# A change to a kernel

A Trainium2 kernel in Tile. Each change is traced through the code before it is run; then its result is given, and at the end why.

## The inputs

From the reference program:

~~~python
D_MODEL = 1024
BATCH = 1
SEQ = 512
DEPTH = 1
CHUNK = 64
Q_BLOCK = 128
N_HEADS_A = 4
HEAD_DIM_A = 128
D_QK_A = 2 * N_HEADS_A * HEAD_DIM_A
D_V_A = 2 * N_HEADS_A * HEAD_DIM_A
D_CONV = D_MODEL
CONV_WIDTH = 3
N_BUCKETS = 32
MAX_DISTANCE = 128
N_GROUPS = 4
EXPERTS_PER_GROUP = 8
N_EXPERTS = N_GROUPS * EXPERTS_PER_GROUP
TOP_K = 2
D_EXPERT = 512
MOE_BLOCK = 512
LN_EPS = 1e-5
RMS_EPS = 1e-6
DEEPNORM_ALPHA = (2.0 * DEPTH) ** 0.25
DEEPNORM_BETA = (8.0 * DEPTH) ** -0.25
N_IN = 2 * D_QK_A + D_V_A + 3 * D_CONV + 2 * D_MODEL
SPLITS = (D_QK_A, 2 * D_QK_A, 2 * D_QK_A + D_V_A,
          2 * D_QK_A + D_V_A + D_CONV, 2 * D_QK_A + D_V_A + 2 * D_CONV,
          2 * D_QK_A + D_V_A + 3 * D_CONV, 2 * D_QK_A + D_V_A + 3 * D_CONV + D_MODEL)
kernel_name = 'hybrid_diffattn_shortconv_hiermoe_deepnorm'
~~~

The reference program's inputs, by name, type and shape:

~~~text
x: float32 [1, 512, 1024]
ln_in_g: float32 [1024]
ln_in_b: float32 [1024]
w_in: float32 [1, 1024, 8192]
b_gate: float32 [1, 2, 1024]
lambda_q: float32 [1, 2, 128]
lambda_k: float32 [1, 2, 128]
subln_g: float32 [1, 256]
rel_bias: float32 [32, 4]
conv_w: float32 [1, 3, 1, 1024]
w_a_proj: float32 [1, 1024, 1024]
w_b_proj: float32 [1, 1024, 1024]
w_o: float32 [1, 1024, 1024]
ln1_g: float32 [1, 1024]
ln1_b: float32 [1, 1024]
w_group: float32 [1, 1024, 4]
b_group: float32 [1, 4]
w_sub: float32 [1, 4, 1024, 8]
b_sub: float32 [1, 4, 8]
w_gate_e: float32 [1, 32, 1024, 512]
w_up_e: float32 [1, 32, 1024, 512]
w_down_e: float32 [1, 32, 512, 1024]
ln2_g: float32 [1, 1024]
ln2_b: float32 [1, 1024]
~~~

## The kernel

This version passes the check below. Parts that the changes do not touch are left out, as marked.

~~~python
from contextlib import ExitStack
import numpy as np
import concourse.bass as bass
import concourse.tile as tile
from concourse import mybir
from concourse._compat import with_exitstack
from concourse.masks import make_identity
F32 = mybir.dt.float32
F32R = mybir.dt.float32r
BF = mybir.dt.bfloat16
I32 = mybir.dt.int32
AF = mybir.ActivationFunctionType
OP = mybir.AluOpType
AX = mybir.AxisListType
PE, ACT, DVE = mybir.EngineType.PE, mybir.EngineType.Activation, mybir.EngineType.DVE
PSUM = bass.MemoryType.PSUM
DRAM = bass.MemoryType.DRAM
S, D = 512, 1024
NT = S // 128
KC = D // 128
H = 4
NE, DE = 32, 512
ALPHA = 2.0 ** 0.25
# ... lines 24 to 26 left out
NPAGE = 22
NDIFF = 640
@with_exitstack
def block(ctx: ExitStack, tc, a, out, dump=None, stop=None):
    nc = tc.nc
    ctx.enter_context(tc.manual_schedule())
    pages = ctx.enter_context(tc.tile_pool(name="pages", bufs=NPAGE))
    small = ctx.enter_context(tc.tile_pool(name="small", bufs=1))
    work = ctx.enter_context(tc.tile_pool(name="work", bufs=2))
# ... lines 36 to 68 stand in the diff
    w_in = rows_of(a["w_in"][0])
    relb = small.tile([32, H], F32, name="relb")
    setup = page("setup")
# ... lines 72 to 77 left out
    def gb_load(name, g, b):
        t = page(name, (1, 2, D))
        nc.scalar.dma_start(t[:, 0], g)
        nc.scalar.dma_start(t[:, 1], b)
        return t
    gb_in = gb_load("gbr_in", *(a[n].rearrange("(o d) -> o d", o=1) for n in ("ln_in_g", "ln_in_b")))
    nc.scalar.dma_start(prm[0:16], a["b_gate"][0].rearrange("g (k p) -> (g k) p", p=128))
    nc.scalar.dma_start(prm[16:40], a["conv_w"][0].rearrange("w o (k p) -> (w o k) p", p=128))
# ... lines 86 to 97 stand in the diff
    class Unit:
        def __init__(self, src, name):
            self.src, self.name = src, name
        def load(self):
            self.raw = page("raw_" + self.name, (128, KC, 256))
            nc.sync.dma_start(self.raw, self.src)
# ... lines 104 to 116 left out
    wa, wb, wo = rows_of(a["w_a_proj"][0]), rows_of(a["w_b_proj"][0]), rows_of(a["w_o"][0])
# ... lines 118 to 134 left out
    class Experts:
        def __init__(self):
            self.free, self.next, self.tiles = 0, 0, {e: [] for e in range(NE)}
            up = lambda n: a[n][0].rearrange("e (k p) f -> e p k f", p=128)
            self.g, self.u, self.d = up("w_gate_e"), up("w_up_e"), up("w_down_e")
# ... lines 140 to 155 left out
    experts = Experts()
    ident = small.tile([128, 128], F32, name="ident")
    make_identity(nc, ident)
# ... lines 159 to 164 stand in the diff
    ps_pv = mix.enter_context(tc.tile_pool(name="ps_pv", bufs=1, space=PSUM))
    def load_gb(rows, name, pool, tag):
        pg = page(name, (128, 2, D))
        for j in range(2):
            for c in range(2):
                ps = pool.tile([128, 512], F32, name=tag)
                nc.tensor.matmul(ps, ones[0:1, :], rows[:, j, c * 512:(c + 1) * 512])
                nc.scalar.copy(pg[:, j, c * 512:(c + 1) * 512], ps)
        return pg[:, 0], pg[:, 1]
    g_in, b_in = load_gb(gb_in, "gb_in", ps_tp, "tp")
# ... lines 175 to 180 left out
    ps = ps_tp.tile([128, 512], F32, name="tp")
# ... lines 182 to 188 left out
    nc.vector.tensor_sub(lam2[:, 2:3], lam2[:, 1:2], lam2[:, 0:1])
    nc.vector.tensor_scalar(lam2[:, 3:4], lam2[:, 2:3], -LAM_INIT, None, op0=OP.add)
    nlam = small.tile([128, 1], F32, name="nlam")
# ... lines 192 to 197 stand in the diff
    utl = lambda k: UTL[k // 4][:, k % 4, :]
    def transpose_split(src, dst_h, dst_l, tt):
        for i in range(2):
            ps = ps_tp.tile([128, 512], F32, name="tp")
# ... lines 202 to 209 left out
    def tok_group(unit, lh, ll, tt, dst):
        ps = ps_mm.tile([128, 512], F32, name="mm")
        o = ps[:, 0:256]
        sl = slice(tt * 128, (tt + 1) * 128)
        for k in range(KC):
            nc.tensor.matmul(o, lh(k)[:, sl], unit.hi[:, k], start=(k == 0), stop=False)
            nc.tensor.matmul(o, ll(k)[:, sl], unit.hi[:, k], start=False, stop=False)
            nc.tensor.matmul(o, lh(k)[:, sl], unit.lo[:, k], start=False, stop=(k == KC - 1))
        dst(o)
# ... lines 219 to 237 stand in the diff
    prep(3, 3)
    v_group(0, 3)
    v_group(1, 2)
    v_group(1, 3)
    BT = page("bias_t", (128, H, 512))
    nc.vector.tensor_copy(relb_b, relb.unsqueeze(2).to_broadcast([32, H, 128]))
    def bias_tile(h):
        ps = ps_lg.tile([128, 2, 512], F32, name="lg")
        nc.tensor.matmul(ps[:, 0], relb_b[:, h], onehot[:, 0:512])
        nc.tensor.matmul(ps[:, 1, 0:128], relb_b[:, h], onehot[:, 512:640])
        bv = page(f"bv{h}", (128, 1024))
        nc.scalar.copy(bv[:, 0:640], ps.rearrange("p a b -> p (a b)")[:, 0:640])
        scr = dram.tile([128, NDIFF + 1], F32, name=f"scr{h}")
        nc.scalar.dma_start(scr[:, 0:NDIFF], bv[:, 0:NDIFF])
        skew = scr.rearrange("p c -> (p c)")[127:127 + 128 * NDIFF].rearrange("(p c) -> p c", c=NDIFF)
# ... lines 253 to 268 stand in the diff
            p = P[:, m, 0:W]
            nc.vector.scalar_tensor_tensor(p, lg[:, m, 0:W], SCALE, BT[:, h, 512 - W:512],
                                           op0=OP.mult, op1=OP.add)
# ... lines 272 to 277 stand in the diff
        nc.vector.scalar_tensor_tensor(P[:, 0, 0:W], P[:, 1, 0:W], sm[:, 5:6], P[:, 0, 0:W],
                                       op0=OP.mult, op1=OP.add)
        yield
# ... lines 281 to 306 stand in the diff
        def __init__(self):
            self.todo, self.run = [], []
        def step(self):
# ... lines 310 to 317 left out
    def col_group(unit, c, xh, xl, dst):
        ps = ps_mm.tile([128, 512], F32, name="mm")
        sl = slice(c * 128, (c + 1) * 128)
# ... lines 321 to 326 left out
    for tt in range(NT):
# ... lines 328 to 332 left out
    ui = 3
    for tt in range(NT):
# ... lines 335 to 337 left out
    ui = 4
    for h in range(H):
        qk[h] = page(f"qk{h}", (128, 4, 512))
        for kind in range(2):
# ... lines 342 to 348 left out
            ui += 1
        behind.todo += [(h, qb) for qb in range(NT)]
    if dump:
# ... lines 352 to 359 stand in the diff
            col_group(units[ui], c, uth, utl,
                      lambda o: nc.scalar.activation(m(k), o, AF.Sigmoid, bias=pcol[:, k:k + 1]))
            if c == 0:
                prep(ui + 3, ui + 2)
            behind.step()
        ui += 1
    while behind.run or behind.todo:
# ... lines 367 to 373 stand in the diff
            col_group(units[ui], c, oth, otl, lambda o: nc.vector.tensor_mul(m(k), o, m(k)))
# ... lines 375 to 384 stand in the diff
            nc.scalar.copy(T[:, c], o)
        def after_ch(c, o):
            k = 2 * j + c
# ... lines 388 to 395 left out
        def after_cb(c, o):
# ... lines 397 to 399 left out
            nc.scalar.copy(czh(k), y)
            nc.vector.tensor_sub(czl(k), y, czh(k).bitcast(F32))
        for fn in (after_cc, after_ch, after_cb):
            for c in range(2):
                col_group(units[ui], c, uth, utl, lambda o: fn(c, o))
# ... lines 405 to 414 stand in the diff
        for c in range(2):
            k = 2 * j + c
            col_group(units[ui], c, uth, utl,
# ... lines 418 to 421 left out
        for c in range(2):
            k = 2 * j + c
            def after_yb(o):
                nc.vector.tensor_mul(sb[c], o, sb[c])
                nc.vector.tensor_add(m(k), m(k), sb[c])
                nc.scalar.copy(mth(k), m(k))
                nc.vector.tensor_sub(mtl(k), m(k), mth(k).bitcast(F32))
            col_group(units[ui], c, czh, czl, after_yb)
            if c == 0:
                prep(ui + 3, ui + 2)
# ... lines 432 to 443 stand in the diff
                prep(ui + 4, ui + 3 if j else ui + 2)
            o_group(ui, j, tt)
        ui += 1
    prep(NU, NU)
    experts.load(5)
    iota1 = small.tile([128, 64], F32, name="iota1")
    nc.gpsimd.iota(iota1, pattern=[[1, 64]], base=1, channel_multiplier=0,
                   allow_small_or_imprecise_dtypes=True)
    desc = small.tile([128, NE], F32, name="desc")
    nc.gpsimd.iota(desc, pattern=[[-1, NE]], base=NE, channel_multiplier=0,
                   allow_small_or_imprecise_dtypes=True)
    tri = small.tile([128, 128], BF, name="tri")
    onesb = small.tile([128, 128], BF, name="onesb")
    nc.gpsimd.memset(onesb, 1.0)
    nc.gpsimd.affine_select(out=tri, in_=onesb, pattern=[[1, 128]], compare_op=OP.is_gt, fill=0.0,
                            base=0, channel_multiplier=-1)
# ... lines 460 to 485 stand in the diff
    RK = small.tile([128, NT, NE], F32, name="rk")
    G = small.tile([128, NT, NE], F32, name="g")
# ... lines 488 to 497 stand in the diff
            for k in range(4):
# ... lines 499 to 514 stand in the diff
        nc.vector.reduce_max(col(0), L[:, 0:4], axis=AX.X)
        nc.vector.tensor_scalar(col(1), col(0), -1.0, None, op0=OP.mult)
        nc.scalar.activation(t4, L[:, 0:4], AF.Exp, bias=col(1), accum_out=col(2))
        nc.vector.scalar_tensor_tensor(no, L[:, 0:4], col(0), desc[:, 0:4], op0=OP.is_equal, op1=OP.mult)
        nc.vector.reduce_max(col(3), no, axis=AX.X)
# ... lines 520 to 526 stand in the diff
        for i in range(2):
            nc.vector.reduce_max(col(4 + i), ms, axis=AX.X)
            nc.vector.scalar_tensor_tensor(ky, ms, col(4 + i), desc, op0=OP.is_equal, op1=OP.mult)
            nc.vector.reduce_max(col(6 + i), ky, axis=AX.X)
# ... lines 531 to 538 stand in the diff
        nc.tensor.matmul(rk[:, 0:NE], tri, mem, start=(tt == 0), stop=True)
        if tt == NT - 1:
# ... lines 541 to 549 stand in the diff
        nc.vector.reciprocal(col(11), col(10))
# ... lines 551 to 573 stand in the diff
    ps_cb = ctx.enter_context(tc.tile_pool(name="ps_cb", bufs=2, space=PSUM))
    ps_mi = ctx.enter_context(tc.tile_pool(name="ps_mi", bufs=1, space=PSUM))
    GU = [ps_gu.tile([128, 2, 2, 128], F32, name=f"gu{i}") for i in range(2)]
    Y = ps_y.tile([128, 4, 256], F32, name="y")
    for t in (*GU, Y):
# ... lines 579 to 586 stand in the diff
                                    op=OP.is_equal)
        for tt in range(NT):
            nc.vector.tensor_tensor(SG[:, tt], S_[:, tt].bitcast(F32),
                                    G[:, tt, 4 * g:4 * g + 4].unsqueeze(2).to_broadcast([128, 4, 64]),
                                    op=OP.mult)
        XG = page(f"xg{g}", (128, KC, 256))
        for k in range(KC):
            if k % 2 == 0:
                ps = ps_cb.tile([128, 512], F32, name="cb")
            o = ps[:, (k % 2) * 256:(k % 2) * 256 + 256]
            sl = slice(k * 128, (k + 1) * 128)
            for tt in range(NT):
                nc.tensor.matmul(o, part(XH, tt)[:, sl], S_[:, tt], start=(tt == 0), stop=False)
                nc.tensor.matmul(o, part(XL, tt)[:, sl], S_[:, tt], start=False, stop=(tt == NT - 1))
            if k % 2:
                (nc.scalar.copy if k % 4 == 1 else nc.vector.tensor_copy)(
                    XG[:, k - 1:k + 1], ps.rearrange("p (k s) -> p k s", k=2))
# ... lines 604 to 663 stand in the diff
        nc.scalar.copy(YS[:, 0], Y)
        nc.vector.tensor_sub(YS[:, 1], Y, YS[:, 0].bitcast(F32))
        return YS
    def combine(ST, YS):
        for tt in range(NT):
            for hf in range(2):
                ps = ps_cb.tile([128, 512], F32, name="cb")
                for c in range(2):
                    for i in range(2):
                        nc.tensor.matmul(ps[:, c * 256:(c + 1) * 256],
                                         ST[:, 2 * hf + c, tt * 128:(tt + 1) * 128], YS[:, i, 2 * hf + c],
                                         start=(i == 0), stop=(i == 1))
                o = u(tt)[:, hf * 512:(hf + 1) * 512]
                nc.vector.tensor_add(o, o, ps)
                yield
    def advance(gen, n):
# ... lines 680 to 782 stand in the diff
            for i in range(4):
                t = page(f"lw{i}", (128, 2, 2, DE))
                nc.sync.dma_start(t[:, :, 0], experts.g[bass.ds(ev, 1), :, 2 * i:2 * i + 2])
                nc.sync.dma_start(t[:, :, 1], experts.u[bass.ds(ev, 1), :, 2 * i:2 * i + 2])
                pg.append(t)
            for i in range(2):
# ... lines 789 to 795 stand in the diff
            nc.vector.reduce_sum(gs, le, axis=AX.X)
            for tt in range(NT):
                F = page(f"lx{tt}")
                xt = F[:, 0:1024].rearrange("p (k s) -> p k s", k=KC)
                h = F[:, 1024:1536]
                ht = F[:, 1536:2048].rearrange("p (f s) -> p f s", f=4)
                for i in range(2):
                    ps = ps_cb.tile([128, 512], F32, name="cb")
                    for k in range(4):
                        sl = slice((4 * i + k) * 128, (4 * i + k + 1) * 128)
# ... lines 806 to 810 left out
                    ps = ps_cb.tile([128, 512], F32, name="cb")
# ... lines 812 to 818 left out
                ps = ps_mi.tile([128, 512], F32, name="mi")
# ... lines 820 to 822 left out
                for hf in range(2):
                    ps = ps_cb.tile([128, 512], F32, name="cb")
                    for f in range(4):
                        nc.tensor.matmul(ps, ht[:, f], pg[4 + f // 2][:, f % 2, hf * 512:(hf + 1) * 512],
                                         start=(f == 0), stop=(f == 3))
                    o = u(tt)[:, hf * 512:(hf + 1) * 512]
# ... lines 829 to 835 stand in the diff
    n = np.abs(rel)
    nf = np.maximum(n, 1).astype(np.float32)
# ... lines 838 to 854 left out
~~~

## The check

Each version is built for the chip and then run in the instruction-level simulator with its race detector on. The run must end, and the outputs must be finite and agree with the reference within bounds. A version can fail by a data race, a semaphore race, a deadlock, NaN or inf, wrong values, a read of memory that it has not written, or a refusal by the build. The simulator fills memory that was never written with NaN and refuses most reads of bytes that still belong to an earlier tile. Tile gives a tile its slot at its first write; tiles of one tag take their slots in the order in which the code first writes them, while other ready work may be reordered; a deadlock over slots is found when the kernel is built.

## Change 1, to the kernel above

~~~diff
--- before.py
+++ after.py
@@ -36,33 +36,44 @@
     dram = ctx.enter_context(tc.tile_pool(name="dram", bufs=1, space=DRAM))
     def page(name, shape=(128, 2048), dt=F32):
         return pages.tile(list(shape), dt, name=name, tag="pg")
+    class Late:
+        def __init__(self, name, dt):
+            self.name, self.dt, self.pages = name, dt, {}
+        def at(self, k):
+            i = k // 4
+            if i not in self.pages:
+                self.pages[i] = page(f"{self.name}{i}", (128, 4, S), self.dt)
+            return self.pages[i][:, k % 4, :]
     def rows_of(w):
         return w.rearrange("(k p) c -> p k c", p=128)
     def rsqrt(dst, src, eps, scale, name):
-        n = src.shape[1]
-        v = work.tile([128, n], F32, name=name + "_v")
-        i = work.tile([128, n], I32, name=name + "_i")
-        t = work.tile([128, n], F32, name=name + "_t")
+        v = work.tile([128, 1], F32, name=name + "_v")
+        i = work.tile([128, 1], I32, name=name + "_i")
+        t = work.tile([128, 1], F32, name=name + "_t")
         y = i.bitcast(F32)
         nc.vector.tensor_scalar(v, src, scale, eps, op0=OP.mult, op1=OP.add)
-        nc.vector.tensor_scalar(i, v.bitcast(I32), 1, None, op0=OP.logical_shift_right)
-        nc.vector.tensor_scalar(i, i, -1, 0x5F3759DF, op0=OP.mult, op1=OP.add)
-        for last in (False, False, True):
-            nc.vector.tensor_mul(t, y, y)
-            nc.vector.tensor_mul(t, t, v)
-            nc.vector.tensor_scalar(t, t, -0.5, 1.5, op0=OP.mult, op1=OP.add)
-            nc.vector.tensor_mul(dst if last else y, y, t)
-    def layer_norm(t, g, b, dst):
+        nc.vector.tensor_scalar(i, v.bitcast(I32), -0.5, float(0x5F3759DF), op0=OP.mult, op1=OP.add)
+        for three in (3.0, 12.0):
+            nc.vector.scalar_tensor_tensor(t, y, v, y, op0=OP.mult, op1=OP.mult)
+            nc.vector.scalar_tensor_tensor(y, t, -three, y, op0=OP.add, op1=OP.mult)
+        nc.vector.scalar_tensor_tensor(t, y, v, y, op0=OP.mult, op1=OP.mult)
+        nc.vector.tensor_scalar(t, t, -1.0 / 8192, 768.0 / 8192, op0=OP.mult, op1=OP.add)
+        nc.vector.tensor_mul(dst, y, t)
+    HALF = (slice(0, 512), slice(512, 1024))
+    def norm_stats(t):
         st = work.tile([128, 2, 6], F32, name="ln_st")
         mv = work.tile([128, 2], F32, name="ln_mv")
         rs = work.tile([128, 1], F32, name="ln_rs")
         for i in range(2):
-            nc.vector.bn_stats(st[:, i], t[:, i * 512:(i + 1) * 512])
+            nc.vector.bn_stats(st[:, i], t[:, HALF[i]])
         nc.vector.bn_aggr(mv, st)
         rsqrt(rs, mv[:, 1:2], 1e-5, 1.0, "ln")
-        nc.vector.tensor_scalar(dst, t, mv[:, 0:1], rs, op0=OP.subtract, op1=OP.mult)
-        nc.vector.tensor_mul(dst, dst, g)
-        nc.vector.tensor_add(dst, dst, b)
+        return mv[:, 0:1], rs
+    def layer_norm(t, g, b):
+        mu, rs = norm_stats(t)
+        for h in HALF:
+            nc.vector.scalar_tensor_tensor(t[:, h], t[:, h], mu, g[:, h], op0=OP.subtract, op1=OP.mult)
+            nc.vector.scalar_tensor_tensor(t[:, h], t[:, h], rs, b[:, h], op0=OP.mult, op1=OP.add)
     U = [page(f"u{i}", (128, 2, D)) for i in range(2)]
     u = lambda tt: U[tt // 2][:, tt % 2, :]
     x_rows = a["x"][0].rearrange("(t p) d -> t p d", p=128)
@@ -86,12 +97,13 @@
     nc.scalar.dma_start(prm[40:42], a["subln_g"].rearrange("o (k p) -> (o k) p", p=128))
     nc.scalar.dma_start(relb, a["rel_bias"])
     wr = small.tile([128, KC, 36], F32, name="wr")
-    rbias = small.tile([36, 1], F32, name="rbias")
+    rbias = small.tile([128, 36], F32, name="rbias")
+    rrow = small.tile([1, 36], F32, name="rrow")
     nc.gpsimd.dma_start(wr[:, :, 0:4], rows_of(a["w_group"][0]))
     for g in range(4):
         nc.gpsimd.dma_start(wr[:, :, 4 + 8 * g:12 + 8 * g], rows_of(a["w_sub"][0, g]))
-    nc.gpsimd.dma_start(rbias[0:4], a["b_group"].rearrange("o g -> g o"))
-    nc.gpsimd.dma_start(rbias[4:36], a["b_sub"][0].rearrange("g (s o) -> (g s) o", o=1))
+    nc.gpsimd.dma_start(rrow[:, 0:4], a["b_group"])
+    nc.gpsimd.dma_start(rrow[:, 4:36], a["b_sub"].rearrange("o g s -> o (g s)"))
     nc.scalar.dma_start(onehot, a["bucket_onehot"])
     nc.scalar.dma_start(lqk[:, 0], a["lambda_q"])
     nc.scalar.dma_start(lqk[:, 1], a["lambda_k"])
@@ -159,6 +171,7 @@
     ones = small.tile([128, 128], F32, name="ones")
     nc.gpsimd.memset(ones, 1.0)
     mix = ExitStack()
+    att = mix.enter_context(tc.tile_pool(name="att", bufs=2))
     ps_mm = mix.enter_context(tc.tile_pool(name="ps_mm", bufs=3, space=PSUM))
     ps_lg = mix.enter_context(tc.tile_pool(name="ps_lg", bufs=1, space=PSUM))
     ps_tp = mix.enter_context(tc.tile_pool(name="ps_tp", bufs=2, space=PSUM))
@@ -192,6 +205,9 @@
     ps = ps_tp.tile([128, 512], F32, name="tp")
     nc.tensor.matmul(ps[:, 0:1], ones[0:1, :], lam2[:, 3:4])
     nc.vector.tensor_copy(nlam, ps[:, 0:1])
+    ps = ps_tp.tile([128, 512], F32, name="tp")
+    nc.tensor.matmul(ps[:, 0:36], ones[0:1, :], rrow)
+    nc.vector.tensor_copy(rbias, ps[:, 0:36])
     UTH = [page(f"uth{i}", (128, 4, S), F32R) for i in range(2)]
     UTL = [page(f"utl{i}", (128, 4, S), F32R) for i in range(2)]
     uth = lambda k: UTH[k // 4][:, k % 4, :]
@@ -219,19 +235,19 @@
     def v_group(j, tt):
         tok_group(units[j], uth, utl, tt,
                   lambda o: nc.vector.tensor_copy(V[tt // 2][:, tt % 2, j * 256:(j + 1) * 256], o))
-    layer_norm(u(0), g_in, b_in, u(0))
+    layer_norm(u(0), g_in, b_in)
     prep(2, 1)
     transpose_split(u(0), UTH, UTL, 0)
-    layer_norm(u(1), g_in, b_in, u(1))
+    layer_norm(u(1), g_in, b_in)
     v_group(0, 0)
     transpose_split(u(1), UTH, UTL, 1)
     prep(2, 2)
     v_group(0, 1)
-    layer_norm(u(2), g_in, b_in, u(2))
+    layer_norm(u(2), g_in, b_in)
     v_group(1, 0)
     transpose_split(u(2), UTH, UTL, 2)
     v_group(1, 1)
-    layer_norm(u(3), g_in, b_in, u(3))
+    layer_norm(u(3), g_in, b_in)
     prep(3, 2)
     v_group(0, 2)
     transpose_split(u(3), UTH, UTL, 3)
@@ -253,16 +269,14 @@
         nc.scalar.dma_start(BT[:, h], skew[:, 0:512])
         nc.gpsimd.memset(BT[0:64, h, 448:512], NEG)
     qk = {}
-    OTH = [page(f"oth{i}", (128, 4, S), F32R) for i in range(2)]
-    OTL = [page(f"otl{i}", (128, 4, S), F32R) for i in range(2)]
-    oth = lambda k: OTH[k // 4][:, k % 4, :]
-    otl = lambda k: OTL[k // 4][:, k % 4, :]
+    OTH, OTL = Late("oth", F32R), Late("otl", F32R)
+    oth, otl = OTH.at, OTL.at
     def attention(h, qb):
         t = qk[h]
         W = (qb + 1) * 128
-        P = page(f"p{h}_{qb}", (128, 4, 512))
+        P = att.tile([128, 2, 512], F32, name="p", bufs=3)
         lg = ps_lg.tile([128, 2, 512], F32, name="lg")
-        sm = work.tile([128, 8], F32, name="sm", bufs=4)
+        sm = work.tile([128, 8], F32, name="sm", bufs=6)
         for m in range(2):
             nc.tensor.matmul(lg[:, m, 0:W], t[:, m, qb * 128:W], t[:, 2 + m, 0:W])
         for m in range(2):
@@ -272,6 +286,7 @@
             nc.vector.reduce_max(sm[:, m:m + 1], p, axis=AX.X)
             nc.vector.tensor_scalar(sm[:, m:m + 1], sm[:, m:m + 1], -1.0, None, op0=OP.mult)
             nc.scalar.activation(p, p, AF.Exp, bias=sm[:, m:m + 1], accum_out=sm[:, 2 + m:3 + m])
+        yield
         nc.vector.reciprocal(sm[:, 4:6], sm[:, 2:4])
         nc.vector.tensor_mul(sm[:, 5:6], sm[:, 5:6], nlam)
         nc.vector.tensor_scalar(P[:, 0, 0:W], P[:, 0, 0:W], sm[:, 4:5], None, op0=OP.mult)
@@ -281,26 +296,28 @@
         ps = ps_tp.tile([128, 512], F32, name="tp")
         for kt in range(qb + 1):
             nc.tensor.transpose(ps[:, kt * 128:(kt + 1) * 128], P[:, 0, kt * 128:(kt + 1) * 128], ident)
-        nc.scalar.copy(P[:, 2, 0:W], ps[:, 0:W])
+        pt = att.tile([128, 512], F32, name="pt")
+        nc.scalar.copy(pt[:, 0:W], ps[:, 0:W])
         yield
         pv = ps_pv.tile([128, 256], F32, name="pv")
         for kt in range(qb + 1):
-            nc.tensor.matmul(pv, P[:, 2, kt * 128:(kt + 1) * 128],
+            nc.tensor.matmul(pv, pt[:, kt * 128:(kt + 1) * 128],
                              V[kt // 2][:, kt % 2, h * 256:(h + 1) * 256],
                              start=(kt == 0), stop=(kt == qb))
-        nc.scalar.activation(P[:, 1, 0:256], pv, AF.Square, accum_out=sm[:, 6:7])
+        o = att.tile([128, 2, 256], F32, name="o")
+        nc.scalar.activation(o[:, 1], pv, AF.Square, accum_out=sm[:, 6:7])
         rsqrt(sm[:, 7:8], sm[:, 6:7], 1e-6, 1.0 / 256, "rms")
-        nc.vector.tensor_scalar(P[:, 3, 0:256], pv, sm[:, 7:8], None, op0=OP.mult)
+        nc.vector.tensor_scalar(o[:, 0], pv, sm[:, 7:8], None, op0=OP.mult)
         yield
         ps = ps_tp.tile([128, 512], F32, name="tp")
         sl = slice(qb * 128, (qb + 1) * 128)
         for c in range(2):
-            nc.tensor.transpose(ps[:, c * 128:(c + 1) * 128], P[:, 3, c * 128:(c + 1) * 128], ident)
+            nc.tensor.transpose(ps[:, c * 128:(c + 1) * 128], o[:, 0, c * 128:(c + 1) * 128], ident)
         for c in range(2):
-            o = ps[:, c * 128:(c + 1) * 128]
+            q = ps[:, c * 128:(c + 1) * 128]
             g = pcol[:, 40 + c:41 + c]
-            nc.scalar.activation(oth(2 * h + c)[:, sl], o, AF.Identity, scale=g)
-            nc.vector.scalar_tensor_tensor(otl(2 * h + c)[:, sl], o, g,
+            nc.scalar.activation(oth(2 * h + c)[:, sl], q, AF.Identity, scale=g)
+            nc.vector.scalar_tensor_tensor(otl(2 * h + c)[:, sl], q, g,
                                            oth(2 * h + c)[:, sl].bitcast(F32),
                                            op0=OP.mult, op1=OP.subtract)
     class Behind:
@@ -352,8 +369,8 @@
         for i in range(2):
             dump("v", V[i].rearrange("p t c -> p (t c)"), i)
             dump("uth", UTH[i].rearrange("p t c -> p (t c)").bitcast(F32), i)
-    M = [page(f"m{i}", (128, 4, S)) for i in range(2)]
-    m = lambda k: M[k // 4][:, k % 4, :]
+    M = Late("m", F32)
+    m = M.at
     for j in range(4):
         for c in range(2):
             k = 2 * j + c
@@ -367,7 +384,7 @@
         behind.step()
     if dump:
         for i in range(2):
-            dump("oth", OTH[i].rearrange("p t c -> p (t c)").bitcast(F32), i)
+            dump("oth", OTH.pages[i].rearrange("p t c -> p (t c)").bitcast(F32), i)
     for j in range(4):
         for c in range(2):
             k = 2 * j + c
@@ -375,10 +392,7 @@
             if c == 0:
                 prep(ui + 3, ui + 2)
         ui += 1
-    CZH = [page(f"czh{i}", (128, 4, S), F32R) for i in range(2)]
-    CZL = [page(f"czl{i}", (128, 4, S), F32R) for i in range(2)]
-    czh = lambda k: CZH[k // 4][:, k % 4, :]
-    czl = lambda k: CZL[k // 4][:, k % 4, :]
+    czh, czl = Late("czh", F32R).at, Late("czl", F32R).at
     for j in range(4):
         T = page(f"conv{j}", (128, 4, S))
         def after_cc(c, o):
@@ -405,10 +419,8 @@
                 if c == 0:
                     prep(ui + 3, ui + 2)
             ui += 1
-    MTH = [page(f"mth{i}", (128, 4, S), F32R) for i in range(2)]
-    MTL = [page(f"mtl{i}", (128, 4, S), F32R) for i in range(2)]
-    mth = lambda k: MTH[k // 4][:, k % 4, :]
-    mtl = lambda k: MTL[k // 4][:, k % 4, :]
+    mth, mtl = Late("mth", F32R).at, Late("mtl", F32R).at
+    gbr_1 = gb_load("gbr_1", a["ln1_g"], a["ln1_b"])
     for j in range(4):
         sbp = page(f"sb{j}", (128, 4, S))
         sb = [sbp[:, c] for c in range(2)]
@@ -432,12 +444,12 @@
         ui += 1
     if dump:
         for i in range(2):
-            dump("m", M[i].rearrange("p t c -> p (t c)"), i)
+            dump("m", M.pages[i].rearrange("p t c -> p (t c)"), i)
     def o_group(n, j, tt):
         dst = u(tt)[:, j * 256:(j + 1) * 256]
         tok_group(units[n], mth, mtl, tt,
                   lambda o: nc.vector.scalar_tensor_tensor(dst, dst, ALPHA, o, op0=OP.mult, op1=OP.add))
-    g1, b1 = load_gb(gb_load("gbr_1", a["ln1_g"], a["ln1_b"]), "gb_1", ps_tp, "tp")
+    g1, b1 = load_gb(gbr_1, "gb_1", ps_tp, "tp")
     for j in range(2):
         for tt in range(NT):
             if tt == 1:
@@ -460,26 +472,22 @@
     row = small.tile([128, 4], F32, name="row")
     nc.gpsimd.iota(row[:, 0:1], pattern=[[0, 1]], base=0, channel_multiplier=1,
                    allow_small_or_imprecise_dtypes=True)
-    slotc = small.tile([128, 2], F32, name="slotc")
-    for par, base in ((0, 0.0), (1, 32.0)):
-        r = row[:, 1:2]
-        nc.vector.tensor_scalar(r, row[:, 0:1], base, None, op0=OP.add)
-        for lim in (128.0, 64.0):
-            nc.vector.tensor_scalar(row[:, 2:3], r, lim, -lim, op0=OP.is_ge, op1=OP.mult)
-            nc.vector.tensor_add(r, r, row[:, 2:3])
-        nc.vector.tensor_scalar(slotc[:, par:par + 1], r, 1.0, None, op0=OP.add)
-    slot2 = small.tile([128, 2], F32, name="slot2")
-    nc.gpsimd.memset(slot2, 4.0 * S)
-    for p in range(2):
-        nc.gpsimd.tensor_copy(slot2[64 * p:64 * p + 64, p:p + 1], slotc[64 * p:64 * p + 64, 0:1])
-    selb = small.tile([NE, 4, 128], F32, name="selb")
-    nc.gpsimd.iota(selb, pattern=[[0, 4], [0, 128]], base=0, channel_multiplier=1,
+    slotc = small.tile([128, 4], F32, name="slotc")
+    slotd = small.tile([128, 2], F32, name="slotd")
+    for t, n in ((slotc, 4), (slotd, 2)):
+        for c in range(n):
+            r = t[:, c:c + 1]
+            nc.vector.tensor_scalar(r, row[:, 0:1], 1.0 - 32 * c, None, op0=OP.add)
+            nc.vector.tensor_scalar(row[:, 1:2], r, 1.0, 128.0, op0=OP.is_lt, op1=OP.mult)
+            nc.vector.tensor_add(r, r, row[:, 1:2])
+            if n == 2:
+                nc.vector.tensor_scalar(row[:, 1:2], r, 65.0, -64.0, op0=OP.is_ge, op1=OP.mult)
+                nc.vector.tensor_add(r, r, row[:, 1:2])
+    slot4 = lambda c: slotc[:, c:c + 1]
+    slot2 = lambda c: slotd[:, c % 2:c % 2 + 1]
+    iota65 = small.tile([128, 128], F32, name="iota65")
+    nc.gpsimd.iota(iota65, pattern=[[1, 128]], base=65, channel_multiplier=0,
                    allow_small_or_imprecise_dtypes=True)
-    for c in range(4):
-        for p in range(4):
-            if (p - c) % 4 >= 2:
-                o = selb[:, c, p * 32:(p + 1) * 32]
-                nc.vector.tensor_scalar(o, o, -1.0, None, op0=OP.add)
     XH = [page(f"xh{i}", (128, 2, D), F32R) for i in range(2)]
     XL = [page(f"xl{i}", (128, 2, D), F32R) for i in range(2)]
     part = lambda t, tt: t[tt // 2][:, tt % 2, :]
@@ -488,10 +496,9 @@
     MEM = small.tile([128, NT, NE], BF, name="mem")
     RKT = small.tile([NE, S], F32R, name="rkt")
     CNT = small.tile([1, NE + 1], I32, name="cnt")
-    def router(tt):
+    rows, gates = {}, {}
+    def turn_x(tt):
         x2 = u(tt)
-        nc.scalar.copy(part(XH, tt), x2)
-        nc.vector.tensor_sub(part(XL, tt), x2, part(XH, tt).bitcast(F32))
         xt = page(f"xt{tt}", (128, 2, KC, 128))[:, 0]
         for i in range(2):
             ps = ps_tp.tile([128, 512], F32, name="tp")
@@ -499,16 +506,18 @@
                 nc.tensor.transpose(ps[:, k * 128:(k + 1) * 128],
                                     x2[:, (i * 4 + k) * 128:(i * 4 + k + 1) * 128], ident)
             nc.scalar.copy(xt[:, 4 * i:4 * i + 4], ps.rearrange("p (k t) -> p k t", k=4))
-        lgt = ps_pv.tile([128, 256], F32, name="pv")
+        nc.scalar.copy(part(XH, tt), x2)
+        nc.gpsimd.tensor_sub(part(XL, tt), x2, part(XH, tt).bitcast(F32))
+        nc.scalar.activation(x2, x2, AF.Copy, scale=ALPHA)
+        rows[tt] = xt
+    def gate(tt):
+        xt = rows.pop(tt)
+        lg = ps_pv.tile([128, 256], F32, name="pv")
         for k in range(KC):
-            nc.tensor.matmul(lgt[0:36, 0:128], wr[:, k, :], xt[:, k, :], start=(k == 0), stop=(k == KC - 1))
-        ls = work.tile([36, 128], F32, name="ls", bufs=1)
-        nc.vector.tensor_scalar(ls, lgt[0:36, 0:128], rbias, None, op0=OP.add)
-        ps = ps_tp.tile([128, 512], F32, name="tp")
-        nc.tensor.transpose(ps[:, 0:36], ls, ident[0:36, 0:36])
+            nc.tensor.matmul(lg[:, 0:36], xt[:, k, :], wr[:, k, :], start=(k == 0), stop=(k == KC - 1))
         L = work.tile([128, 36], F32, name="L", bufs=1)
-        nc.vector.tensor_copy(L, ps[:, 0:36])
-        w = work.tile([128, 16], F32, name="rw", bufs=1)
+        nc.vector.tensor_add(L, lg[:, 0:36], rbias)
+        w = work.tile([128, 16], F32, name="rw")
         col = lambda i: w[:, i:i + 1]
         t4 = work.tile([128, 4], F32, name="t4", bufs=1)
         no = work.tile([128, 4], F32, name="no", bufs=1)
@@ -520,7 +529,7 @@
         nc.vector.tensor_scalar(no, desc[:, 0:4], col(3), NEG, op0=OP.not_equal, op1=OP.mult)
         ms = work.tile([128, NE], F32, name="ms", bufs=1)
         ky = work.tile([128, NE], F32, name="ky", bufs=1)
-        oh = [work.tile([128, NE], F32, name=f"oh{i}", bufs=1) for i in range(2)]
+        oh = [work.tile([128, NE], F32, name=f"oh{i}") for i in range(2)]
         nc.vector.tensor_add(ms.rearrange("p (g s) -> p g s", g=4),
                              L[:, 4:36].rearrange("p (g s) -> p g s", g=4),
                              no.unsqueeze(2).to_broadcast([128, 4, 8]))
@@ -531,8 +540,12 @@
             nc.vector.tensor_scalar(oh[i], desc, col(6 + i), None, op0=OP.is_equal)
             if i == 0:
                 nc.vector.scalar_tensor_tensor(ms, oh[0], 3 * NEG, ms, op0=OP.mult, op1=OP.add)
+        nc.vector.tensor_add(MEM[:, tt, :], oh[0], oh[1])
+        gates[tt] = w, oh
+    def rank(tt):
+        w, oh = gates.pop(tt)
+        col = lambda i: w[:, i:i + 1]
         mem = MEM[:, tt, :]
-        nc.vector.tensor_add(mem, oh[0], oh[1])
         rk = ps_pv.tile([128, 256], F32, name="pv")
         for i in range(tt):
             nc.tensor.matmul(rk[:, 0:NE], onesb, MEM[:, i, :], start=(i == 0), stop=False)
@@ -541,9 +554,13 @@
             ct = ps_tp.tile([128, 512], F32, name="tp")
             for i in range(NT):
                 nc.tensor.matmul(ct[0:1, 0:NE], onesb[:, 0:1], MEM[:, i, :], start=(i == 0), stop=(i == NT - 1))
+        nc.vector.scalar_tensor_tensor(RK[:, tt, :], rk[:, 0:NE], 1.0, mem, op0=OP.add, op1=OP.mult)
+        if tt == NT - 1:
             nc.vector.tensor_copy(CNT[:, 0:NE], ct[0:1, 0:NE])
             nc.vector.reduce_max(CNT[:, NE:NE + 1], CNT[:, 0:NE], axis=AX.X)
-        nc.vector.scalar_tensor_tensor(RK[:, tt, :], rk[:, 0:NE], 1.0, mem, op0=OP.add, op1=OP.mult)
+        ps = ps_tp.tile([128, 512], F32, name="tp")
+        nc.tensor.transpose(ps[0:NE, 0:128], RK[:, tt, :], ident)
+        nc.scalar.copy(RKT[:, tt * 128:(tt + 1) * 128], ps[0:NE, 0:128])
         nc.vector.tensor_sub(col(8), col(5), col(4))
         nc.scalar.activation(col(9), col(8), AF.Exp)
         nc.vector.scalar_tensor_tensor(col(10), col(9), 1.0, col(2), op0=OP.add, op1=OP.mult)
@@ -551,23 +568,35 @@
         nc.vector.tensor_mul(col(12), col(11), col(9))
         nc.vector.tensor_scalar(G[:, tt, :], oh[0], col(11), None, op0=OP.mult)
         nc.vector.scalar_tensor_tensor(G[:, tt, :], oh[1], col(12), G[:, tt, :], op0=OP.mult, op1=OP.add)
-        ps = ps_tp.tile([128, 512], F32, name="tp")
-        nc.tensor.transpose(ps[0:NE, 0:128], RK[:, tt, :], ident)
-        nc.scalar.copy(RKT[:, tt * 128:(tt + 1) * 128], ps[0:NE, 0:128])
-        nc.scalar.activation(x2, x2, AF.Copy, scale=ALPHA)
-    for tt in range(NT):
-        for j in range(2):
-            o_group(ui + j, 2 + j, tt)
-        layer_norm(u(tt), g1, b1, u(tt))
-        if dump:
-            dump("x2", u(tt), tt)
-        router(tt)
+    for t in range(NT + 2):
+        if t < NT:
+            for j in range(2):
+                o_group(ui + j, 2 + j, t)
+        if 1 <= t <= NT:
+            turn_x(t - 1)
+        if 2 <= t <= NT + 1:
+            rank(t - 2)
+        if t < NT:
+            layer_norm(u(t), g1, b1)
+            if dump:
+                dump("x2", u(t), t)
+        if 1 <= t <= NT:
+            gate(t - 1)
     experts.load(8)
     if dump:
         dump("rk", RK.rearrange("p t e -> p (t e)"), 0)
         dump("g", G.rearrange("p t e -> p (t e)"), 0)
         dump("cnt", CNT, 0)
     mix.close()
+    mw = ctx.enter_context(tc.tile_pool(name="mw", bufs=2))
+    selb = mw.tile([NE, 4, 128], F32, name="selb", bufs=1)
+    nc.gpsimd.iota(selb, pattern=[[0, 4], [0, 128]], base=0, channel_multiplier=1,
+                   allow_small_or_imprecise_dtypes=True)
+    for c in range(4):
+        for p in range(4):
+            if (p - c) % 4 >= 2:
+                o = selb[:, c, p * 32:(p + 1) * 32]
+                nc.gpsimd.tensor_scalar(o, o, -1.0, None, op0=OP.add)
     ps_gu = ctx.enter_context(tc.tile_pool(name="ps_gu", bufs=1, space=PSUM))
     ps_y = ctx.enter_context(tc.tile_pool(name="ps_y", bufs=1, space=PSUM))
     ps_t = ctx.enter_context(tc.tile_pool(name="ps_t", bufs=1, space=PSUM))
@@ -579,8 +608,8 @@
         nc.vector.memset(t, 0.0)
     disp = {}
     def dispatch(g):
-        S_ = work.tile([128, NT, 4, 64], F32R, name="S", bufs=1)
-        SG = work.tile([128, NT, 4, 64], F32, name="SG", bufs=1)
+        S_ = mw.tile([128, NT, 4, 64], F32R, name="S", bufs=1)
+        SG = mw.tile([128, NT, 4, 64], F32, name="SG", bufs=1)
         for tt in range(NT):
             nc.vector.tensor_tensor(S_[:, tt], iota1.unsqueeze(1).to_broadcast([128, 4, 64]),
                                     RK[:, tt, 4 * g:4 * g + 4].unsqueeze(2).to_broadcast([128, 4, 64]),
@@ -604,60 +633,56 @@
         ps = ps_mi.tile([128, 512], F32, name="mi")
         for tt in range(NT):
             nc.tensor.matmul(ps[:, 0:256], ones, SG[:, tt], start=(tt == 0), stop=(tt == NT - 1))
-        WR = work.tile([128, 4, 64], F32, name="WR")
+        WR = mw.tile([128, 4, 64], F32, name="WR")
         nc.scalar.copy(WR, ps[:, 0:256].rearrange("p (e s) -> p e s", e=4))
         disp[g] = XG, WR
-    def gate_up(e):
+    def up_round(gu, x, pg):
+        for k in range(KC):
+            for j in range(4):
+                nc.tensor.matmul(gu[32 * j:32 * j + 32], x(k),
+                                 pg[k // 2][:, k % 2, :, j * 128:(j + 1) * 128],
+                                 start=(k == 0), stop=(k == KC - 1))
+    def down_round(y, r, ht, pg):
+        for f in range(4):
+            for p in range(4):
+                c = (p - r) % 4
+                nc.tensor.matmul(y(c)[32 * p:32 * p + 32], ht[:, f],
+                                 pg[4 + f // 2][:, f % 2, c * 256:(c + 1) * 256],
+                                 start=(f == 0), stop=(f == 3))
+    def count(e, engines=(PE, ACT, DVE)):
+        return nc.values_load(CNT[0:1, e:e + 1], engines=engines, min_val=0, max_val=S,
+                              skip_runtime_bounds_check_because="a count of at most S tokens")
+    def gate_up(e, n):
         XG, _ = disp[e // 4]
         gu = GU[e % 2]
         pg = experts.tiles[e]
-        n = nc.tensor.value_load(CNT[0:1, e:e + 1], min_val=0, max_val=S)
-        def go(q):
-            s0 = (e % 4) * 64 + q * 32
-            for k in range(KC):
-                for j in range(4):
-                    nc.tensor.matmul(gu[32 * j:32 * j + 32, q], XG[:, k, s0:s0 + 32],
-                                     pg[k // 2][:, k % 2, :, j * 128:(j + 1) * 128],
-                                     start=(k == 0), stop=(k == KC - 1))
-        go(0)
+        x = lambda q: lambda k: XG[:, k, (e % 4) * 64 + q * 32:(e % 4) * 64 + q * 32 + 32]
+        up_round(gu[:, 0], x(0), pg)
         with tc.If(n > 32):
-            go(1)
-        sil = work.tile([128, 2, 128], F32, name="sil")
-        h = work.tile([128, 2, 128], F32, name="h")
+            up_round(gu[:, 1], x(1), pg)
+        sil = mw.tile([128, 2, 128], F32, name="sil")
+        h = mw.tile([128, 2, 128], F32, name="h")
         nc.scalar.activation(sil, gu[:, :, 0, :], AF.Silu)
         nc.vector.tensor_mul(h, sil, gu[:, :, 1, :])
-        return n, h
+        return h
     def turn(e, h):
         _, WR = disp[e // 4]
-        ps = ps_t.tile([128, 2, 128], F32, name="t")
+        ps = ps_t.tile([128, 4, 128], F32, name="t")
         for q in range(2):
             nc.tensor.transpose(ps[:, q], h[:, q], ident)
-        ht = work.tile([128, 2, 4, 32], F32, name="ht")
-        for q in range(2):
-            nc.vector.tensor_mul(ht[:, q], ps[:, q].rearrange("p (j s) -> p j s", j=4),
-                                 WR[:, e % 4, q * 32:(q + 1) * 32].unsqueeze(1).to_broadcast([128, 4, 32]))
+        ht = mw.tile([128, 2, 4, 32], F32, name="ht")
+        nc.vector.tensor_mul(ht, ps[:, 0:2].rearrange("p q (j s) -> p q j s", j=4),
+                             WR[:, e % 4].rearrange("p (q s) -> p q s", q=2).unsqueeze(2)
+                             .to_broadcast([128, 2, 4, 32]))
         return ht
-    def down(e, n, ht):
-        pg = experts.tiles[e]
-        def go(q):
-            r = 2 * (e % 2) + q
-            for f in range(4):
-                for p in range(4):
-                    c = (p - r) % 4
-                    nc.tensor.matmul(Y[32 * p:32 * p + 32, c], ht[:, q, f],
-                                     pg[4 + f // 2][:, f % 2, c * 256:(c + 1) * 256],
-                                     start=(f == 0), stop=(f == 3))
-        go(0)
-        with tc.If(n > 32):
-            go(1)
-    def slot_rows(pr):
-        sel = work.tile([NE, 4, 128], F32R, name="sel", bufs=1)
-        nc.vector.tensor_scalar(sel, selb, float(2 * pr), None, op0=OP.is_equal)
-        ST = page(f"st{pr}", (128, 4, S), F32R)
+    def slot_rows(name, make_sel, slots, base):
+        sel = mw.tile([NE, 4, 128], F32R, name="sel", bufs=1)
+        make_sel(sel)
+        ST = page("st" + name, (128, 4, S), F32R)
         for c in range(4):
             ps = ps_mi.tile([128, 512], F32, name="mi")
             nc.tensor.matmul(ps, sel[:, c], RKT)
-            nc.vector.tensor_scalar(ST[:, c], ps, slotc[:, c % 2:c % 2 + 1], None, op0=OP.is_equal)
+            nc.vector.tensor_scalar(ST[:, c], ps, base, slots(c), op0=OP.subtract, op1=OP.is_equal)
         return ST
     def halves(pr):
         YS = page(f"ys{pr}", (128, 2, 4, 256), F32R)
@@ -680,103 +705,104 @@
         for _ in range(n):
             if gen is None or next(gen, "end") == "end":
                 return
-    def overflow(e, base, R, F, so, sg, wo_, sel):
+    def overflow(e, n):
         pg = experts.tiles[e]
-        mine = lambda t, tt: t[:, tt, e:e + 1].to_broadcast([128, 64])
-        xg = F[0:64, 0:1024]
-        xt = F[:, 1024:1536].rearrange("p (k s) -> p k s", k=KC)
-        h = F[:, 1536:1792]
-        ht = F[:, 1792:2048].rearrange("p (q s) -> p q s", q=2)
-        nc.vector.tensor_scalar(F[:, 1536:1600], iota1, float(base), None, op0=OP.add)
-        for tt in range(NT):
-            nc.vector.tensor_tensor(so[:, tt], F[:, 1536:1600], mine(RK, tt), op=OP.is_equal)
-            nc.vector.tensor_tensor(sg[:, tt], so[:, tt].bitcast(F32), mine(G, tt), op=OP.mult)
+        mine = lambda t: t[:, :, e:e + 1].to_broadcast([128, NT, 128])
+        so = mw.tile([128, NT, 128], F32R, name=f"so{e}", tag="S", bufs=1)
+        sg = mw.tile([128, NT, 128], F32, name=f"sg{e}", tag="SG", bufs=1)
+        wo_ = mw.tile([128, 128], F32, name="wo", bufs=1)
+        nc.vector.tensor_tensor(so, iota65.unsqueeze(1).to_broadcast([128, NT, 128]), mine(RK), op=OP.is_equal)
+        F = page(f"ovf{e}")
+        xg = F[:, 0:1024]
+        xt = F[:, 1024:2048].rearrange("p (k s) -> p k s", k=KC)
         for hf in range(2):
             ps = ps_cb.tile([128, 512], F32, name="cb")
-            sl = slice(hf * 512, (hf + 1) * 512)
             for tt in range(NT):
-                nc.tensor.matmul(ps[0:64], so[:, tt], part(XH, tt)[:, sl], start=(tt == 0), stop=False)
-                nc.tensor.matmul(ps[0:64], so[:, tt], part(XL, tt)[:, sl], start=False, stop=(tt == NT - 1))
-            nc.scalar.copy(xg[:, sl], ps[0:64])
+                nc.tensor.matmul(ps, so[:, tt], part(XH, tt)[:, HALF[hf]], start=(tt == 0), stop=False)
+                nc.tensor.matmul(ps, so[:, tt], part(XL, tt)[:, HALF[hf]], start=False, stop=(tt == NT - 1))
+            nc.scalar.copy(xg[:, HALF[hf]], ps)
+        nc.vector.tensor_tensor(sg, so.bitcast(F32), mine(G), op=OP.mult)
+        ST = slot_rows(f"o{e}", lambda sel: nc.vector.tensor_scalar(
+            sel, row[0:NE, 0:1].unsqueeze(2).to_broadcast([NE, 4, 128]), float(e), None,
+            op0=OP.is_equal), slot4, 64.0)
+        for i in range(2):
+            ps = ps_cb.tile([128, 512], F32, name="cb")
+            for k in range(4):
+                nc.tensor.transpose(ps[:, k * 128:(k + 1) * 128],
+                                    xg[:, (4 * i + k) * 128:(4 * i + k + 1) * 128], ident)
+            nc.scalar.copy(xt[:, 4 * i:4 * i + 4], ps.rearrange("p (k s) -> p k s", k=4))
         ps = ps_mi.tile([128, 512], F32, name="mi")
         for tt in range(NT):
-            nc.tensor.matmul(ps[:, 0:64], ones, sg[:, tt], start=(tt == 0), stop=(tt == NT - 1))
-        nc.scalar.copy(wo_, ps[:, 0:64])
-        ps = ps_cb.tile([128, 512], F32, name="cb")
-        for k in range(KC):
-            nc.tensor.transpose(ps[:, k * 64:(k + 1) * 64], xg[:, k * 128:(k + 1) * 128], ident[0:64, 0:64])
-        nc.vector.tensor_copy(xt, ps.rearrange("p (k s) -> p k s", k=KC))
-        gu = ps_mi.tile([128, 512], F32, name="mi").rearrange("p (g f) -> p g f", g=2)
-        for k in range(KC):
-            for p in range(2):
-                nc.tensor.matmul(gu[64 * p:64 * p + 64], xt[:, k],
-                                 pg[k // 2][:, k % 2, :, p * 256:(p + 1) * 256],
-                                 start=(k == 0), stop=(k == KC - 1))
-        nc.scalar.activation(h, gu[:, 0], AF.Silu)
-        nc.vector.tensor_mul(h, h, gu[:, 1])
-        ps = ps_t.tile([128, 2, 128], F32, name="t")
-        for q in range(2):
-            nc.tensor.transpose(ps[:, q], h[:, q * 128:(q + 1) * 128], ident)
-        for q in range(2):
-            nc.vector.tensor_mul(ht[:, q].rearrange("p (j s) -> p j s", j=2),
-                                 ps[:, q].rearrange("p (j s) -> p j s", j=2),
-                                 wo_.unsqueeze(1).to_broadcast([128, 2, 64]))
-        y = ps_mi.tile([128, 512], F32, name="mi")
-        for f in range(4):
-            for p in range(2):
-                nc.tensor.matmul(y[64 * p:64 * p + 64], ht[:, f % 2, 64 * (f // 2):64 * (f // 2) + 64],
-                                 pg[4 + f // 2][:, f % 2, p * 512:(p + 1) * 512],
-                                 start=(f == 0), stop=(f == 3))
-        nc.scalar.copy(R[:, 2], y)
-        nc.vector.tensor_sub(R[:, 3], y, R[:, 2].bitcast(F32))
-        nc.vector.tensor_scalar(sel[:, 0], selb[:, 3, 0:1].to_broadcast([NE, 128]), float(e), None,
-                                op0=OP.is_equal)
-        ps = ps_mi.tile([128, 512], F32, name="mi")
-        nc.tensor.matmul(ps, sel[:, 0], RKT)
-        for p in range(2):
-            nc.vector.tensor_scalar(R[:, p], ps, slot2[:, p:p + 1], float(base), op0=OP.subtract,
-                                    op1=OP.is_equal)
-        for tt in range(NT):
-            for p in range(2):
-                ps = ps_cb.tile([128, 512], F32, name="cb")
-                for i in range(2):
-                    nc.tensor.matmul(ps, R[:, p, tt * 128:(tt + 1) * 128], R[:, 2 + i],
-                                     start=(i == 0), stop=(i == 1))
-                o = u(tt)[:, p * 512:(p + 1) * 512]
-                nc.vector.tensor_add(o, o, ps)
+            nc.tensor.matmul(ps[:, 0:128], ones, sg[:, tt], start=(tt == 0), stop=(tt == NT - 1))
+        nc.scalar.copy(wo_, ps[:, 0:128])
+        x = lambda r: lambda k: xt[:, k, 32 * r:32 * r + 32]
+        up_round(GU[0][:, 0], x(0), pg)
+        for r in range(1, 4):
+            with tc.If(n > 64 + 32 * r):
+                up_round(GU[r // 2][:, r % 2], x(r), pg)
+        sil = F[:, 0:512].rearrange("p (q s) -> p q s", q=4)
+        h = F[:, 512:1024].rearrange("p (q s) -> p q s", q=4)
+        for i in range(2):
+            q = slice(2 * i, 2 * i + 2)
+            nc.scalar.activation(sil[:, q], GU[i][:, :, 0, :], AF.Silu)
+            nc.vector.tensor_mul(h[:, q], sil[:, q], GU[i][:, :, 1, :])
+        ps = ps_t.tile([128, 4, 128], F32, name="t")
+        for r in range(4):
+            nc.tensor.transpose(ps[:, r], h[:, r], ident)
+        ht = F[:, 0:512].rearrange("p (q j s) -> p q j s", q=4, j=4)
+        nc.vector.tensor_mul(ht, ps.rearrange("p q (j s) -> p q j s", j=4),
+                             wo_.rearrange("p (q s) -> p q s", q=4).unsqueeze(2).to_broadcast([128, 4, 4, 32]))
+        ys = []
+        for i in range(2):
+            ps = ps_cb.tile([128, 512], F32, name="cb")
+            nc.vector.memset(ps, 0.0)
+            ys.append(ps.rearrange("p (c d) -> p c d", c=2))
+        y = lambda c: ys[c // 2][:, c % 2]
+        down_round(y, 0, ht[:, 0], pg)
+        for r in range(1, 4):
+            with tc.If(n > 64 + 32 * r):
+                down_round(y, r, ht[:, r], pg)
+        YS = page(f"yso{e}", (128, 2, 4, 256), F32R)
+        for i in range(2):
+            c = slice(2 * i, 2 * i + 2)
+            nc.scalar.copy(YS[:, 0, c], ys[i])
+            nc.vector.tensor_sub(YS[:, 1, c], ys[i], YS[:, 0, c].bitcast(F32))
+        advance(combine(ST, YS), 9)
     dispatch(0)
     adding = None
+    n = count(0)
     for e in range(NE):
-        n, h = gate_up(e)
+        nn = count(e + 1) if e + 1 < NE else None
+        h = gate_up(e, n)
         advance(adding, 4)
         ht = turn(e, h)
         advance(adding, 8)
-        down(e, n, ht)
-        n = nc.values_load(CNT[0:1, e:e + 1], engines=(PE, ACT, DVE), min_val=0, max_val=S)
-        with tc.If(n > 64):
-            room = (page(f"ovr{e}", (128, 4, 512), F32R), page(f"ovf{e}"),
-                    work.tile([128, NT, 64], F32R, name="so", bufs=1),
-                    work.tile([128, NT, 64], F32, name="sg", bufs=1),
-                    work.tile([128, 64], F32, name="wo", bufs=1),
-                    work.tile([NE, 4, 128], F32R, name="sel", bufs=1))
-            overflow(e, 64, *room)
-            with tc.If(n > 128):
-                overflow(e, 128, *room)
+        pg = experts.tiles[e]
+        y = lambda c: Y[:, c]
+        down_round(y, 2 * (e % 2), ht[:, 0], pg)
+        with tc.If(n > 32):
+            down_round(y, 2 * (e % 2) + 1, ht[:, 1], pg)
+            with tc.If(n > 64):
+                overflow(e, n)
+        n = nn
         experts.done(e)
         if e % 2:
-            adding = combine(slot_rows(e // 2), halves(e // 2))
+            pr = e // 2
+            ST = slot_rows(str(pr), lambda sel: nc.vector.tensor_scalar(
+                sel, selb, float(2 * pr), None, op0=OP.is_equal), slot2, 0.0)
+            adding = combine(ST, halves(pr))
         if e % 4 == 3 and e + 1 < NE:
             dispatch(e // 4 + 1)
     advance(adding, 8)
     n = nc.values_load(CNT[0:1, NE:NE + 1], min_val=0, max_val=S)
     with tc.If(n > 192):
-        nth = work.tile([128, 1], F32, name="nth", bufs=1)
+        nth = mw.tile([128, 1], F32, name="nth", bufs=1)
         lrow = page("lrow", (128, 16, 128))
         late, le = (lrow[:, i].rearrange("p (t e) -> p t e", e=NE) for i in range(2))
         oh = lrow[:, 2, 0:NE]
         nc.vector.memset(nth, float(NE + 1))
         nc.vector.scalar_tensor_tensor(late, RK, 192.5, G, op0=OP.is_gt, op1=OP.mult)
-        identr = work.tile([128, 128], F32R, name="identr", bufs=1)
+        identr = mw.tile([128, 128], F32R, name="identr", bufs=1)
         nc.vector.tensor_copy(identr, ident)
         with tc.For_i(0, NE, 1) as ev:
             pg = []
@@ -789,7 +815,7 @@
                 t = page(f"lw{4 + i}", (128, 2, D))
                 nc.sync.dma_start(t, experts.d[bass.ds(ev, 1), :, 2 * i:2 * i + 2])
                 pg.append(t)
-            gs = work.tile([128, NT], F32, name="gs", bufs=1)
+            gs = mw.tile([128, NT], F32, name="gs", bufs=1)
             nc.vector.tensor_scalar(nth, nth, -1.0, None, op0=OP.add)
             nc.vector.tensor_scalar(oh, desc, nth, None, op0=OP.is_equal)
             nc.vector.tensor_tensor(le, late, oh.unsqueeze(1).to_broadcast([128, NT, NE]), op=OP.mult)
@@ -829,7 +855,7 @@
                     nc.vector.tensor_add(o, o, ps)
     g2, b2 = load_gb(gb_load("gbr_2", a["ln2_g"], a["ln2_b"]), "gb_2", ps_cb, "cb")
     for tt in range(NT):
-        layer_norm(u(tt), g2, b2, u(tt))
+        layer_norm(u(tt), g2, b2)
         nc.sync.dma_start(out[0, tt * 128:(tt + 1) * 128], u(tt))
 def t5_onehot():
     rel = np.arange(NDIFF, dtype=np.int32) - (S - 1)
~~~

### Trace

1. Hunk by hunk.
- `Late`: creates pages of tag `pg` on first `at(k)`. `rsqrt`: fewer DVE operations on `[128,1]` tiles. `layer_norm`: in place, two halves.
- `rbias` becomes `[128,36]`, filled from new `rrow` `[1,36]` through a PE broadcast in a `tp` bank.
- New SBUF pool `att` (`p` x3, `pt` x2, `o` x2) replaces one page per attention block; `sm` goes to 6 slots; one more `yield`.
- `OTH/OTL/M/CZ/MT` become `Late`; `gbr_1` is loaded before the `sb` loop.
- `slotc` (4 columns), `slotd` (2), `iota65`; `selb` moves to `mw`.
- Router split into `turn_x`, `gate`, `rank`, skewed over `NT + 2` trips; a subtraction moves to GpSimd.
- Expert loop: counts loaded one ahead, `overflow` nested under `n > 32` and rewritten for 128 slots, tags `S`/`SG` shared.

2. `rsqrt` algebra. First trip, `three = 3.0`: y1 = y(vy² − 3) = −2·n1, where n1 is the Newton step. Second, `12.0`: t = 4v·n1², y2 = (t − 12)(−2·n1) = 8·n1(3 − v·n1²) = 16·n2. Last: t = 256v·n2²; the true step is y2/16·(1.5 − t/512) = y2(0.09375 − t/8192). The code has `768.0 / 8192` = 0.09375 and `-1.0 / 8192`. Equal. The integer seed goes through fp32 arithmetic, which the Trainium skill calls exact only below 2^24; near 1.6e9 that rounds by about 64 units of the bit pattern, far below the seed's own error.

3. `layer_norm`: (t − mu)·g, then ·rs + b. This is algebraically the old form. `HALF` is defined before it; each half reads only its own columns after the statistics.

4. `rrow`: both DMAs cover columns 0:4 and 4:36 before `matmul(ps[:, 0:36], ones[0:1, :], rrow)`; `ones` is memset earlier. In `gate`, lhsT `xt[:, k, :]` is [128,128], rhs `wr[:, k, :]` is [128,36], output [128,36]; `rbias` has the same column order. Legal: one PSUM input.

5. Attention slots. Stages: A logits and exp, B scaling, C transposes into `pt`, D `pv` and `o`, E outputs. `p` lives A to C, three stages, 3 slots. `pt` spans C–D and `o` D–E, 2 slots each. `sm` spans A–D, 6 slots. The lines of `Behind.step` are left out; with one block admitted per step every count suffices. Only `P[:, 0]` and `P[:, 1]` are now used, which fits `[128, 2, 512]`.

6. Do `Late` pages change slots? A slot is taken at first write anyway, so creation order now merely follows write order. `oth(...)` is written before its `bitcast` read in the next instruction. All writers of `oth` have finished by the end of the `while behind.run` loop, before `col_group(..., oth, otl, ...)`.

7. `gbr_1` holds a page through the `sb` loop. Can that deadlock? Tight point: j = 2, the second unit, call it 37. Assuming two pages per split unit (the split lines are left out): U 2, UT 4, CZ 4, M 2, first MT pair 2, `sb` 1, `gbr_1` 1, unit 37 2, raw 38 1: 19. `mth(4)`, `mtl(4)` and raw 39 make 22, so the split of 38 must wait. PE goes on: column 1 of unit 37 needs only another of three `ps_mm` banks, finishes, and frees two pages; they serve the split of 38. The split of 39 then waits, while PE runs column 1 of unit 38, already split, in a free bank. That frees unit 38 and the four UT pages. No cycle on the printed lines, though close.

8. Router order. Trip t = 0: `o_group`, `layer_norm(0)`. t = 1: `turn_x(0)`, `layer_norm(1)`, `gate(0)`. t = 2: `turn_x(1)`, `rank(0)`, `gate(1)`. t = 5: `rank(3)`. `rank(tt)` reads MEM 0..tt, all written by then. `rw` and `oh` have two slots and at most two live. `x2` is scaled by ALPHA after the transposes, the XH copy and the GpSimd subtraction, all traced before it. GpSimd touches SBUF only.

9. Slot constants. `slotd` column 1: p = 0 gives −31, +128 = 97, −64 = 33; p = 32 gives 1; p = 127 gives 96 − 64 = 32. This is (p + 32) mod 64 + 1, as before. `slotc` column c gives (p − 32c) mod 128 + 1. `down_round` puts round r at c = (p − r) % 4, so block P, chunk c holds r = (P − c) % 4, slots 32r + 1 onward. They agree, and `base` 64 against `iota65` values 65..192 agrees too. The late path starts at `192.5`.

10. Space. After `mix.close()`, `mw` takes about selb 2, S 4, SG 4, WR 2, sil 2, h 2, ht 2, sel 2, wo 0.5, identr 0.5 = 21 KiB; `att` was 20 KiB and is gone. The old code held about 21 KiB of the same in `work` plus 2 KiB of `selb`. Net growth is negative. PSUM later: GU 2, Y 2, `t` 1, `cb` 2, `mi` 1 = 8 banks; `[128, 4, 128]` still fills one.

11. Overflow pages. `F`, `ST`, then `YS`: three in one conditional, where two served before. `F`'s last readers are the `down_round` matmuls, before the first copy into `YS`, so two are live at once. The previous `adding` had 12 advances for 8 yields and has given back its pair. `so`/`sg` take the `S`/`SG` slots, whose readers in `dispatch` are all earlier.

12. Overflow data. Skipped rounds leave GU with older, finite values (memset at the start) and `wo_` is zero there. `ys` banks are memset, so skipped parts are zero. Both `ps_cb` slots are held by `ys` until YS is copied; `combine` follows. `sil` overwrites `xg` after its transposes, `ht` overwrites `sil` after the multiply.

13. PSUM flags. The Trainium skill says a first matmul clears the bits of its bank in the quadrants it writes. In `up_round` each j has its own quadrant and in `down_round` each p has its own; rounds follow one another, so no second group opens in a live one.

14. Operands. The `ht` multiply has three free dimensions and one PSUM input. `tensor_scalar` with an immediate then a pointer scalar: both kinds are fp32. Conditionals run on PE, ACT and DVE, the engines `count` loads; `overflow` uses no others. `n = nn` gives each trip its own count.

15. Weighing: no certain fault found. The riskiest new access is the page held by `gbr_1`, closed by PE's progress through `col_group(units[ui], c, czh, czl, after_yb)`; next is the third page in `overflow`, closed by `F`'s last read in `down_round`. The forecast is a pass, with a slot deadlock the main alternative.

Verdict before the run: it passes the check (chance of passing: 74 in 100).

### Result

The version deadlocked.

~~~text
DeadlockException: Deadlock detected!
Tile ovf0_4955 (needed by I-4933, BassTileConditionalBlock from kernel.py::783) is waiting for a slot of tag 'pg' of pool 'pages' (bufs=22); only 20 of that tag's slots are held (by u0_68, u1_69, we0_0_4059, we0_1_4062, we0_2_4065, we0_3_4068, we0_4_4071, we0_5_4683, we1_0_4685, we1_1_4688, we1_2_4691, we1_3_4694, we1_4_4697, we1_5_4699, we2_0_4701, xg0_4753, xh0_4109, xh1_4110, xl0_4111, xl1_4112), but this control-flow block can't start until as many are free as its body uses.
If the tiles on a line above must be live at the same time, raise bufs= for their tag or give some of them another tag.
  line 877, in kernel: with tile.TileContext(nc) as tc:
~~~

## Trying a fix

The block from line 783 waits for `pg` slots; its first missing tile is `ovf0_4955`. Of 22 slots 20 are held: `u0`, `u1`, six of `we0`, six of `we1`, `we2_0`, `xg0`, two `xh`, two `xl`. Two are free. The rewritten `overflow` names three pages: `F`, `ST` and `YS = page(f"yso{e}", ...)`. Step 11 counted two live at once, but the block must find as many slots free as its body uses before it starts, and `F` cannot give its slot back first. The old body used `ovr` and `ovf`, two. The added `yso` page set this off. A repair must hold `YS` outside `pg`. The one-slot tags `S` and `SG` each have 4 KiB per partition, exactly one half of `YS`, and `so` and `sg` are already consumed there.

~~~diff
--- before.py
+++ after.py
@@ -689,5 +689,5 @@
         nc.scalar.copy(YS[:, 0], Y)
         nc.vector.tensor_sub(YS[:, 1], Y, YS[:, 0].bitcast(F32))
-        return YS
+        return YS[:, 0], YS[:, 1]
     def combine(ST, YS):
         for tt in range(NT):
@@ -697,5 +697,5 @@
                     for i in range(2):
                         nc.tensor.matmul(ps[:, c * 256:(c + 1) * 256],
-                                         ST[:, 2 * hf + c, tt * 128:(tt + 1) * 128], YS[:, i, 2 * hf + c],
+                                         ST[:, 2 * hf + c, tt * 128:(tt + 1) * 128], YS[i][:, 2 * hf + c],
                                          start=(i == 0), stop=(i == 1))
                 o = u(tt)[:, hf * 512:(hf + 1) * 512]
@@ -763,9 +763,10 @@
             with tc.If(n > 64 + 32 * r):
                 down_round(y, r, ht[:, r], pg)
-        YS = page(f"yso{e}", (128, 2, 4, 256), F32R)
+        YS = (mw.tile([128, 4, 256], F32R, name=f"yh{e}", tag="S", bufs=1),
+              mw.tile([128, 4, 256], F32R, name=f"yl{e}", tag="SG", bufs=1))
         for i in range(2):
             c = slice(2 * i, 2 * i + 2)
-            nc.scalar.copy(YS[:, 0, c], ys[i])
-            nc.vector.tensor_sub(YS[:, 1, c], ys[i], YS[:, 0, c].bitcast(F32))
+            nc.scalar.copy(YS[0][:, c], ys[i])
+            nc.vector.tensor_sub(YS[1][:, c], ys[i], YS[0][:, c].bitcast(F32))
         advance(combine(ST, YS), 9)
     dispatch(0)
~~~

The body now uses two pages, `F` and `ST`, and two are free. The halves of `YS` are 1024 four-byte elements each, the size `dispatch` already gives `S` and `SG`, so space does not grow. The last reads of `so` and `sg` precede their first writes. The new risk is reuse of a one-slot SBUF tag inside one conditional, though `mi` is already reused so. A later pair with `st` and `ys` still live, or a fault hidden until now, remains possible. Chance of passing: 70 in 100.

The patched version passed the check.

The run confirms that one `pg` page fewer in the body ends the deadlock; the patched version was not run on a chip. The patch cures the fault. The two halves now keep the `S` and `SG` slots until the combine matmuls have read them, and a following `dispatch` can write those slots only after that. "A repair must hold `YS` outside `pg`" is too strong: lowering the 13 expert pages is another place. The run does not show why `F`'s slot was not reused.

## Why change 1 failed

The rule comes from the message: a control-flow block "can't start until as many are free as its body uses". The message does not print the body's need. The block reads `we0` through `pg = experts.tiles[e]`, so those pages cannot go before it starts. Before the change, `room` was made once, outside `overflow`, and shared by both of its calls, which kept the need within the free slots.

On a chip. The build stops while the instructions are being ordered, so no program exists and nothing reaches a chip.

The trace in hindsight. Step 11 went wrong. It saw "three in one conditional, where two served before" and closed with "two are live at once". It assumed that `F`'s slot would pass to `YS` inside the block, and never counted the slots free when the block starts.

The printed code nearly gives that count. `experts.load(5)` and `experts.load(8)` suggest 13 expert pages, and the message bears this out; `U`, `XH`, `XL` and `xg0` are printed.

Why the body counts as three is not printed: in the patched version `so` and the first half of `YS` share the one slot of tag `S` inside the same block.

Step 11's remark about `adding` is true but idle, because `adding` is None at e = 0. Step 15 ranked `gbr_1` first among the deadlock risks; the patched version leaves that load alone and passed, so that was not the fault. It ranked the third page in `overflow` second, which was the fault, and closed it with step 11's wrong argument.

To carry over. When a change adds a tile of a nearly full tag inside the body of a control-flow block, such as a `tc.If`, count the slots still held when the block starts, including those the block itself reads, and compare the rest with the tiles that the body takes. Do not rely on one page's slot passing to another inside the block to lower that number: here it did not, although the one-slot tags `S` and `SG` are reused inside the block in the patched version.
